# A change to a kernel

A Trainium2 kernel in raw Bass. Each change is traced through the code before it is run; then its result is given, and at the end why.

## The inputs

From the reference program:

~~~python
D_MODEL = 1024
BATCH = 1
SEQ = 256
DEPTH = 2
DEC_BATCH = 1
DEC_SEQ = 64
PAST_LEN = 512
CHUNK = 64
N_A_LAYERS = DEPTH // 2
N_B_LAYERS = DEPTH - N_A_LAYERS
N_DENSE = (DEPTH + 1) // 2
N_MOE = DEPTH // 2
GDN_HEADS = 8
GDN_DK = 128
GDN_DV = 128
GDN_QK_W = GDN_HEADS * GDN_DK
GDN_V_W = GDN_HEADS * GDN_DV
GDN_CONV_DIM = 2 * GDN_QK_W + GDN_V_W
GDN_IN_W = GDN_CONV_DIM + GDN_V_W + 2 * GDN_HEADS
CONV_W = 4
FOX_HEADS = 16
FOX_HEAD_DIM = D_MODEL // FOX_HEADS
FOX_W = FOX_HEADS * FOX_HEAD_DIM
KV_PROJ_W = 2 * FOX_W + FOX_HEADS
Q_BLOCK = 128
D_FF = 2816
N_EXPERTS = 8
TOP_K = 2
D_FF_EXPERT = 2816
NORM_EPS = 1e-6
kernel_name = "yoco_gdn_fox_stream_step"
~~~

The reference program's inputs, by name, type and shape:

~~~text
x_prompt: float32 [1, 256, 1024]
x_sample: float32 [1, 64, 1024]
c_prompt: float32 [1, 1024]
c_sample: float32 [1, 1024]
cache_k: float32 [1, 512, 16, 64]
cache_v: float32 [1, 512, 16, 64]
cache_logf: float32 [1, 512, 16]
state_delta: float32 [1, 1, 8, 128, 128]
state_conv: float32 [1, 1, 3, 3072]
ada_w: float32 [2, 1024, 6144]
ada_b: float32 [2, 6144]
pre_mix_g: float32 [2, 1024]
post_mix_g: float32 [2, 1024]
pre_ffn_g: float32 [2, 1024]
post_ffn_g: float32 [2, 1024]
gdn_w_in: float32 [1, 1024, 4112]
gdn_conv_w: float32 [1, 4, 3072]
gdn_a_log: float32 [1, 8]
gdn_dt_bias: float32 [1, 8]
gdn_o_gain: float32 [1, 128]
gdn_w_out: float32 [1, 1024, 1024]
kv_norm_g: float32 [1024]
kv_ada_w: float32 [1024, 2048]
kv_ada_b: float32 [2048]
kv_w: float32 [1024, 2064]
kv_b_f: float32 [16]
fox_w_q: float32 [1, 1024, 1024]
fox_w_o: float32 [1, 1024, 1024]
ffn_w_gate: float32 [1, 1024, 2816]
ffn_w_up: float32 [1, 1024, 2816]
ffn_w_down: float32 [1, 2816, 1024]
moe_router_w: float32 [1, 1024, 8]
moe_router_b: float32 [1, 8]
moe_w_gate: float32 [1, 8, 1024, 2816]
moe_w_up: float32 [1, 8, 1024, 2816]
moe_w_down: float32 [1, 8, 2816, 1024]
~~~

## The kernel

This version passes the check below. Parts that the changes do not touch are left out, as marked.

~~~python
import numpy as np
import concourse.bass as bass
import concourse.mybir as mybir
from concourse.alu_op_type import AluOpType as ALU
from contextlib import ExitStack
F32 = mybir.dt.float32
F32R = mybir.dt.float32r
I32 = mybir.dt.int32
U32 = mybir.dt.uint32
ACT = mybir.ActivationFunctionType
AX = mybir.AxisListType
P = 128
D = 1024
KT = D // P
TP, TS = 256, 64
T = TP + TS
STREAMS = ((0, TP), (TP, TS))
TOKEN_TILES = ((0, 128), (128, 128), (256, 64))
# ... lines 19 to 24 left out
FH, FD = 16, 64
# ... lines 26 to 31 left out
SPL = 3
# ... lines 33 to 43 left out
    def __init__(self, sem):
        self.sem, self.n = sem, 0
    def take(self, count):
        before = self.n
        self.n += count
        return before
class Serial:
    def __init__(self, sem):
        self.sem, self.n = sem, 0
# ... lines 53 to 86 left out
        _, name, k0, kts, c0, n = UP[j]
# ... lines 88 to 126 left out
    before = {first["ffn_up"]: ADA_EARLY, first["kv_w"]: ADA_EARLY + 1}
# ... lines 128 to 137 left out
class Kernel:
    def __init__(self, nc, ctx, i, o):
# ... lines 140 to 147 left out
        sb = self.sb
        self.raw = sb("raw", [P, RAW, SLAB])
        self.x_flat, self.y_flat = sb("xT", [P, 3 * D]), sb("yT", [P, 3 * D])
        self.xT, self.yT = (t[:, 0:KT * T].rearrange("p (k n) -> p k n", k=KT) for t in (self.x_flat, self.y_flat))
        self.x_tok, self.y_tok = (t[:].rearrange("p (t n) -> p t n", t=3) for t in (self.x_flat, self.y_flat))
        self.ident = sb("ident", [P, P])
        self.eps = sb("eps", [P, 1])
        self.ones = sb("ones", [P, P])
        self.tri_incl = sb("tri_incl", [P, P])
        self.tri_strict = sb("tri_strict", [P, P])
# ... lines 158 to 164 stand in the diff
        self.ps = [ctx.enter_context(nc.psum_tensor(f"bank{b}", [P, 512], F32)) for b in range(8)]
        self.raw_full = [self.sem(f"raw_full{s}") for s in range(RAW)]
        self.raw_split = self.sem("raw_split")
        self.hi_ready = self.sem("hi_ready")
        self.split_read = self.sem("split_read")
        self.ada_full = [self.sem(f"ada_full{s}") for s in range(2 * SPL)]
# ... lines 171 to 175 left out
        self.sig = {n: Signal(self.sem(f"mix_{n}")) for n in ("scaled", "added", "squared", "summed", "part", "logs", "root", "coef",
                                                              "times", "by_act", "by_dve", "hi", "lo", "crossed", "grown", "old", "turned", "copied")}
        self.half_copied, self.half_turned = self.sig["copied"].sem, self.sig["turned"].sem
        self.sig["copied"].take(1), self.sig["turned"].take(1)
        self.rstd = self.x_flat[:, KT * T:KT * T + T]
# ... lines 181 to 187 stand in the diff
        self.late_in = self.sem("late_in")
        self.emptied, self.emptied_count = self.sem("emptied"), 0
        self.GAINS = {"pre_mix": 0, "post_mix": 16, "pre_ffn": 32, "post_ffn": 48, "kv": 64}
    def sb(self, name, shape, dt=F32):
        return self.ctx.enter_context(self.nc.sbuf_tensor(name, shape, dt))
    def sem(self, name):
        return self.ctx.enter_context(self.nc.semaphore(name))
    def split_buffers(self, stack, name):
        self.w_hi, self.w_lo = (stack.enter_context(self.nc.sbuf_tensor(f"{part}_{name}", [P, SPL, SLAB], F32R, side="right", align_bytes=128))
# ... lines 197 to 200 left out
    def slab_view(self, t, slot, words, cols, kts, width):
        return t[:, slot, 0:kts * width].rearrange("p (k n) -> p k n", k=kts)[:, :, words:words + cols]
# ... lines 203 to 209 left out
    def load_next(self, sp):
        p = self.loaded
        if p >= RAW:
            kind, n = self.ring[p - RAW]
            sp.wait_ge(self.raw_split if kind == "w" else self.ada_read, n + 1)
# ... lines 215 to 218 left out
        else:
            for words, cols, kts, src in self.slabs[n]:
                width = sum(part[1] for part in self.slabs[n])
                sp.dma_start(self.slab_view(self.raw, p % RAW, words, cols, kts, width), src).then_inc(full, 16)
# ... lines 223 to 242 left out
    def split_lo(self, dve, n):
# ... lines 244 to 246 left out
        w_hi, w_lo = self.halves_of(n)
# ... lines 248 to 277 left out
        for _ in range(min(count, self.ada_total - self.ada_done[eng])):
# ... lines 279 to 316 left out
    def first_pe(self, pe, n):
        part, j = divmod(n, ADA_GROUP // 2)
        block, half = FIRST_BLOCKS[n // 2], n % 2
        bank = (self.ps[0], self.ps[7])[part]
# ... lines 321 to 325 left out
    def first_turn(self, pe, part):
        pe.wait_ge((self.half_copied, self.ada_copied)[part], 1)
        bank = (self.ps[0], self.ps[6])[part]
# ... lines 329 to 334 left out
    def first_dve(self, dve, part):
        dve.wait_ge((self.half_turned, self.ada_turned)[part], 1)
        bank, blocks = (self.ps[0], self.ps[6])[part], slice(part, 4, 2)
# ... lines 338 to 341 left out
    def three(self, pe, out, w_hi, w_lo, x_hi, x_lo, start, stop):
        pe.matmul(out, w_hi, x_hi, start=start, stop=False)
        pe.matmul(out, w_hi, x_lo, start=False, stop=False)
        return pe.matmul(out, w_lo, x_hi, start=False, stop=stop)
    def store(self, eng, q, dst, src):
        eng.dma_start(dst, src).then_inc(self.stores[q], 16)
        self.n_store[q] += 16
    def x_normed(self, kt, s):
        return self.ps[1 + kt // 2][:, kt % 2 * TP:kt % 2 * TP + TP] if s == 0 else self.ps[5][:, kt * TS:(kt + 1) * TS]
    def gain(self, name, layer=0):
        c = self.GAINS[name] + KT * layer
        return self.vec_b[:, c:c + KT]
    def mod_tiles(self, layer, which):
        c = which * KT + (layer * (N_ADA + 2 * KT))
        return self.mod[:, c:c + KT, :]
SH_M, SC_M, GT_M, SH_F, SC_F, GT_F = range(6)
KV_MOD = N_ADA
def setup_phase(k):
    nc, i = k.nc, k.i
    x_tok = k.y_tok
    with nc.sbuf_tensor("row_squares", [P, D], F32) as row_squares, \
# ... lines 363 to 366 left out
            nc.sbuf_tensor("x_squares", [P, 3], F32) as ss, nc.sbuf_tensor("x_diag", [P, 3, P], F32) as diag, \
            nc.semaphore("rows_in") as rows_in, nc.semaphore("first_in") as first_in, nc.semaphore("x_root") as root, nc.semaphore("x_diag_ready") as diag_ready, \
            nc.semaphore("small_in") as small_in, nc.semaphore("const_ready") as const_ready, \
            nc.semaphore("turned") as turned, nc.semaphore("copied") as copied, \
            nc.semaphore("c_cleared") as cleared, nc.semaphore("c_ready") as cond_ready, nc.Block() as block:
# ... lines 372 to 379 left out
        def other(dst, src):
            late.append((dst, src))
# ... lines 382 to 391 left out
        rows(rows_a[48:64], i["kv_ada_b"].rearrange("(r c) -> r c", c=P))
        rows(rows_a[64:112], i["ada_b"][1].rearrange("(r c) -> r c", c=P))
# ... lines 394 to 400 stand in the diff
        for dst, name in ((k.a_log, "gdn_a_log"), (k.dt_bias, "gdn_dt_bias")):
            for c in range(2):
                other(dst[:, H * c:H * c + H], i[name][0].partition_broadcast(P))
            for part in range(2):
                other(dst[TS * part:TS * part + TS, 2 * H:GC], i[name][0, 4 * part:4 * part + 4].partition_broadcast(TS))
        turns = [([rows_b[:]], 89, k.vec_b[:].unsqueeze(1), 89)]
        for t, (t0, nt) in enumerate(TOKEN_TILES):
# ... lines 408 to 415 left out
        def _(sp):
            for n in range(ADA_GROUP // 2):
                k.ada_load(sp, n)
            k.load_through(sp, ADA_GROUP // 2)
# ... lines 420 to 446 left out
        def _(pe):
            def turn(n):
                ins, width, _, _ = turns[n]
                if n >= 2:
                    pe.wait_ge(copied, n - 1)
                for q, src in enumerate(ins):
                    last = pe.transpose(k.ps[6 + n % 2][:, q * width:(q + 1) * width], src, k.ident[0:src.shape[0], 0:src.shape[0]])
                last.then_inc(turned, 1)
# ... lines 455 to 475 left out
        def _(act):
# ... lines 477 to 495 left out
            run(act.activation(ss[:], ss[:], ACT.Ln, scale=1.0 / D, bias=k.eps[:]))
            act.activation(ss[:], ss[:], ACT.Exp, scale=-0.5).then_inc(root, 1)
            k.first_act(act, 0)
            k.ahead_hi(act, 0)
# ... lines 500 to 505 stand in the diff
            for rs in (slice(0, TS), slice(TS, P)):
# ... lines 507 to 513 stand in the diff
                src = k.ps[6 + n % 2][:, 0:len(ins) * width].rearrange("p (q n) -> p q n", n=inner)
                dve.tensor_copy(dst, src).then_inc(copied, 1)
            for n in range(n_first):
# ... lines 517 to 523 left out
            dve.wait_ge(copied, len(turns))
# ... lines 525 to 529 left out
class Renewal:
    def __init__(self, k, gain, scale, shift, halves=True, residual=True, router=False):
        self.k, self.gain, self.scale, self.shift, self.hi, self.lo = k, gain, scale, shift, None, None
# ... lines 533 to 535 left out
        take = {n: s.take for n, s in k.sig.items()}
# ... lines 537 to 550 left out
        sig = self.k.sig
# ... lines 552 to 558 left out
        k, sig = self.k, self.k.sig
# ... lines 560 to 565 left out
        k, sig = self.k, self.k.sig
# ... lines 567 to 599 left out
        for kt in range(self.n_act):
# ... lines 601 to 606 left out
        for kt in range(self.n_act, KT):
            self.scale_dve(dve, kt)
    def act(self, act):
        k, sig = self.k, self.k.sig
# ... lines 611 to 621 left out
        for kt in range(1, KT):
# ... lines 623 to 628 left out
        k, sig = self.k, self.k.sig
# ... lines 630 to 649 left out
        for kt in range(self.n_act, KT):
            self.scale_dve(dve, kt)
        for kt in range(4, KT):
# ... lines 653 to 665 left out
    def __init__(self, k, src, hi, lo):
        self.k, self.src, self.hi, self.lo = k, src, hi, lo
        self.hi0, self.lo0 = k.sig["hi"].take(KT), k.sig["lo"].take(KT)
# ... lines 669 to 673 left out
        for kt in range(KT):
            act.activation(self.hi[:, kt, :], self.src[:, kt, :], ACT.Copy).then_inc(self.k.sig["hi"].sem, 1)
    def dve(self, dve):
        for kt in range(KT):
            dve.wait_ge(self.k.sig["hi"].sem, self.hi0 + kt + 1)
            dve.tensor_tensor(self.lo[:, kt, :], self.src[:, kt, :], self.hi[:, kt, :], ALU.subtract).then_inc(self.k.sig["lo"].sem, 1)
def mixed_phase(k, n0, n_slabs, n_k, x_hi, x_lo, gate, gain, sums, renewal, row_out=None, modulation=False):
    nc, sig = k.nc, k.sig
    groups = n_slabs // len(n_k)
    emptied, emptied0 = k.emptied, k.emptied_count
    k.emptied_count += 2 * KT
    take = {n: sig[n].take for n in sig}
# ... lines 686 to 694 left out
        grown = (sums[:, 4, 0:T], sums[:, 5, 0:T])
# ... lines 696 to 713 left out
            def bank_free(tile):
                if tile >= 6:
                    pe.wait_ge(emptied, emptied0 + 2 * (tile - 5))
            def old_sums():
                pe.wait_ge(sig["old"].sem, old0 + 2 * KT - 1)
# ... lines 719 to 727 left out
            def aside(s, step):
                if s == n_slabs - 1 and step == n_k[-1]:
                    old_sums()
                begin_modulation(s, step)
            dense_tiles(k, pe, n0, n_slabs, n_k, x_hi, x_lo, k.ps[0:6], bank_free, half_done=sig["part"].sem, aside=aside)
            modulate(1)
            pe.wait_ge(sig["summed"].sem, summed0 + KT - 2)
            pe.matmul(sum_bank, k.ones[:], y_sum, start=True, stop=False)
            pe.wait_ge(sig["squared"].sem, squared0 + KT)
            pe.matmul(sum_bank, k.ones[:], k.squares[:, (KT - 1) % 2, :], start=False, stop=True).then_inc(sig["part"].sem, 1)
            modulate(1)
            pe.wait_ge(sig["crossed"].sem, crossed0 + KT)
            pe.matmul(cross_bank, k.ones[:], cross_sum, start=True, stop=True)
            pe.wait_ge(sig["grown"].sem, grown0 + KT - 1)
            pe.matmul(grown_bank, k.ones[:], grown_sum, start=True, stop=True).then_inc(sig["part"].sem, 1)
# ... lines 743 to 748 left out
                    act.wait_ge(sig["part"].sem, part0 + 1)
# ... lines 750 to 752 left out
                    act.wait_ge(sig["summed"].sem, summed0 + t - 2)
                if t == 0:
                    act.wait_ge(sig["old"].sem, old0 + 2 * KT - 1)
                act.activation(y_sum if t == 0 else k.squares[:, t % 2, :], bank[:, 0:T], ACT.Square).then_inc(sig["squared"].sem, 1)
# ... lines 757 to 760 left out
                    act.wait_ge(sig["grown"].sem, grown0 + t - 2)
# ... lines 762 to 768 left out
                act.activation(k.yT[:, kt, :] if kt else old_sum, k.xT[:, kt, :], ACT.Square).then_inc(sig["old"].sem, 1)
# ... lines 770 to 778 left out
            act.wait_ge(sig["part"].sem, part0 + 2)
            run(act.activation(r_y, sum_bank, ACT.Ln, scale=1.0 / D, bias=k.eps[:]))
            act.activation(r_y, r_y, ACT.Exp, scale=-0.5).then_inc(sig["root"].sem, 1)
            act.wait_ge(sig["crossed"].sem, crossed0 + KT + 1)
# ... lines 783 to 789 left out
                    dve.wait_ge(sig["squared"].sem, squared0 + t + 1)
                    if t >= 2:
                        dve.wait_ge(sig["summed"].sem, summed0 + t - 1)
                    dve.tensor_tensor(y_sum, y_sum, k.squares[:, t % 2, :], ALU.add).then_inc(sig["summed"].sem, 1)
                dve.wait_ge(emptied, emptied0 + 2 * t + 1)
                if t == 0:
                    dve.tensor_tensor(cross_sum, k.yT[:, t, :], k.xT[:, t, :], ALU.mult).then_inc(sig["crossed"].sem, 1)
                else:
                    dve.wait_ge(sig["crossed"].sem, crossed0 + t)
                    run(dve.tensor_tensor(cross, k.yT[:, t, :], k.xT[:, t, :], ALU.mult))
                    dve.tensor_tensor(cross_sum, cross_sum, cross, ALU.add).then_inc(sig["crossed"].sem, 1)
# ... lines 801 to 803 left out
                        dve.wait_ge(sig["grown"].sem, grown0 + t - 1)
                    dve.tensor_tensor(grown_sum, grown_sum, grown[t % 2], ALU.add).then_inc(sig["grown"].sem, 1)
# ... lines 806 to 819 left out
                        dve.wait_ge(sig["old"].sem, old0 + KT + kt - 1)
                        dve.tensor_tensor(old_sum, old_sum, k.yT[:, kt, :], ALU.add).then_inc(sig["old"].sem, 1)
# ... lines 822 to 825 left out
            dve.wait_ge(sig["part"].sem, part0 + 3)
# ... lines 827 to 830 left out
            dve.tensor_scalar(cross, cross, 0.0, None, ALU.max).then_inc(sig["crossed"].sem, 1)
            run(add_grown(k, dve, slice(0, 2)))
def dense_tiles(k, pe, n0, n_slabs, n_k, x_hi, x_lo, banks, bank_free, x_ready=None, aside=None, half_done=None):
# ... lines 834 to 837 left out
        w_hi, w_lo = (k.half_view(half, 256, n_k[g]) for half in k.halves_of(m))
# ... lines 839 to 872 left out
    nc, n0, n_slabs = k.nc, k.first["w_in"], 16
# ... lines 874 to 881 left out
            nc.semaphore("rows_kept") as rows_kept, nc.sbuf_tensor("gate_a", [P, 2, GC], F32) as ta, \
# ... lines 883 to 888 left out
        def _(sp):
            for n in range(n0 + 3, n0 + n_slabs):
                if n == n0 + RAW + 1:
                    for dst, src in k.late:
                        sp.dma_start(dst, src).then_inc(k.late_in, 16)
                k.load_through(sp, k.at(n))
        @block.tensor
        def _(pe):
            def bank_free(tile):
                if tile - 6 >= QKV_T:
                    pe.wait_ge(z_ready, tile - 5 - QKV_T)
                elif tile >= 6:
                    pe.wait_ge(xp_ready, tile - 5)
# ... lines 902 to 991 left out
                                      k.gain("pre_mix")[:, tiles].unsqueeze(2).to_broadcast([P, KT // 2, 2]), ALU.mult))
# ... lines 993 to 1027 left out
        def _(pool):
            for t in range(QKV_T):
                if t >= 4:
                    pool.wait_ge(conv_done, t - 3)
                pool.memset(xp[:, t % 4, 0:3], 0.0)
                pool.tensor_copy(xp[:, t % 4, TP + 3:TP + 6], k.conv_cols[:, t, 4:7]).then_inc(xp_ctx, 1)
                pool.wait_ge(xp_ready, t + 1)
                pool.tensor_copy(last_rows[:, t, 0:3], xp[:, t % 4, TP:TP + 3])
                pool.tensor_copy(last_rows[:, t, 3:6], xp[:, t % 4, T + 3:T + 6]).then_inc(rows_kept, 1)
# ... lines 1037 to 1039 left out
    sig = k.sig
    squared, squared0 = sig["squared"].sem, sig["squared"].take(pieces)
    summed, summed0 = sig["summed"].sem, sig["summed"].take(pieces)
# ... lines 1043 to 1047 left out
        def _(sp):
            for n in range(ADA_GROUP, ADA_GROUP + 2 * SPL):
                k.ada_load(sp, n)
        @block.scalar
        def _(act):
            act.preload_act_table_set(LOG_EXP)
            for j in range(pieces):
                act.wait_ge(summed, summed0 + j + 1)
                act.activation(inv[:, j, :], k.ps[1 + j % 4][:], ACT.Ln, bias=k.eps[:]).then_inc(logs, 1)
            for j in range(pieces):
                act.wait_ge(logs, logs0 + j + 1)
                act.activation(inv[:, j, :], inv[:, j, :], ACT.Exp, scale=-0.5).then_inc(root, 1)
            k.ada_act(act, 5)
        @block.tensor
        def _(pe):
            for j in range(pieces):
                pe.wait_ge(squared, squared0 + j + 1)
                if j >= 4:
                    pe.wait_ge(logs, logs0 + j - 3)
                pe.matmul(k.ps[1 + j % 4][:], k.ones[:], sq[:, j % 4, :], start=True, stop=True).then_inc(summed, 1)
            k.ada_pe(pe, 5)
# ... lines 1069 to 1081 left out
def delta_phase(k, qkv, lnb, g, oT, z_silu, hi, lo, last_rows):
# ... lines 1083 to 1088 left out
    with ExitStack() as mem:
        def sb(name, shape):
            return mem.enter_context(nc.sbuf_tensor(name, shape, F32))
# ... lines 1092 to 1105 left out
        gc_sum, nb_ready, gcol_exp, ug_ready, rows_done = (sem(n) for n in (
            "gc_sum", "nb_ready", "gcol_exp", "ug_ready", "rows_done"))
# ... lines 1108 to 1117 left out
        sig = k.sig
        squared, squared0 = sig["squared"].sem, sig["squared"].take(5)
        gated, gated0 = sig["added"].sem, sig["added"].take(5)
        summed, summed0 = sig["summed"].sem, sig["summed"].take(5)
# ... lines 1122 to 1127 left out
        block = mem.enter_context(nc.Block())
        b = k.ps
        U = (0, 1, 2)
        S = 2
# ... lines 1132 to 1157 left out
        def by64(bank, nh=H):
# ... lines 1159 to 1222 left out
            def turn(u, src, banks):
                for h in range(H):
                    if u < S:
                        last = pe.transpose(by128(banks[h // 4])[:, h % 4, :], src[:, h, :], k.ident[:])
                    else:
                        rs, j = part_of(h)
                        last = pe.matmul(by128(banks[0])[rs, j, :], src[:, h, :], k.ident[:], start=True, stop=True)
                return last
# ... lines 1231 to 1564 left out
        def _(act):
# ... lines 1566 to 1646 left out
            def high(n):
                act.wait_ge(scaled, scaled0 + n + 1)
                act.activation(piece(hi, n), piece(oT, n), ACT.Copy).then_inc(hi_done, 1)
# ... lines 1650 to 1669 left out
def copy_phase(k, n0, n_slabs, n_k, x_hi, x_lo, dst, scale=1.0, renewal=None, rows=None, caches=None, modulation=False):
    nc = k.nc
    groups = n_slabs // len(n_k)
    emptied, emptied0 = k.emptied, k.emptied_count
    k.emptied_count += 2 * groups
    with nc.Block() as block:
        @block.sync
        def _(sp):
            if caches is not None:
# ... lines 1679 to 1685 stand in the diff
        @block.tensor
        def _(pe):
# ... lines 1688 to 1693 stand in the diff
                        None if renewal is None else (lambda kt: renewal.high_ready(pe, kt), lambda kt: renewal.ready(pe, kt)),
                        aside=modulated(k, pe) if modulation else rows.turns(pe) if rows is not None else None)
        @block.scalar
        def _(act):
            def finish(group):
                act.wait_ge(k.split_read, n0 + (group + 1) * len(n_k))
                for t in (2 * group, 2 * group + 1):
                    act.activation(dst[:, t, :], k.ps[t % 6][:, 0:T], ACT.Copy, scale=scale).then_inc(emptied, 1)
# ... lines 1702 to 1707 stand in the diff
                k.ahead_hi(act, n0 + s + AHEAD)
                if s == 0 and modulation:
                    k.ada_act(act, ADA_GROUP + 1)
            finish(groups - 1)
        @block.gpsimd
        def _(pool):
            if caches is not None:
                renewal.ready(pool, KT - 1)
                caches.pool(pool)
# ... lines 1717 to 1730 left out
def ffn_up_phase(k, h_hi, h_lo, a_hi, a_lo, renewal):
    nc, n0, n_slabs = k.nc, k.first["ffn_up"], FT
    with nc.sbuf_tensor("gate_silu", [P, 2, T], F32) as gs, \
            nc.semaphore("gate_ready") as gate_ready, nc.semaphore("a_ready") as a_ready, \
            nc.semaphore("a_hi_ready") as hi_ready, nc.semaphore("a_lo_ready") as lo_ready, nc.Block() as block:
        a32 = (k.rstd, k.y_flat[:, KT * T:KT * T + T])
        @block.sync
        def _(sp):
            k.load_through(sp, k.at(n0 + n_slabs - 1) + RAW)
        @block.tensor
        def _(pe):
            def bank_free(tile):
                if tile >= 6:
                    pe.wait_ge(a_ready, (tile - 6) // 2 + 1)
            k.ada_pe(pe, 1)
            dense_tiles(k, pe, n0, n_slabs, [KT], h_hi, h_lo, k.ps[0:6], bank_free,
                        (lambda kt: renewal.high_ready(pe, kt), lambda kt: renewal.ready(pe, kt)), aside=modulated(k, pe))
        @block.scalar
        def _(act):
# ... lines 1750 to 1754 left out
            def high(f):
                act.wait_ge(a_ready, f + 1)
                act.activation(a_hi[:, f, :], a32[f % 2], ACT.Copy).then_inc(hi_ready, 1)
# ... lines 1758 to 1770 left out
        def _(dve):
# ... lines 1772 to 1782 left out
            for s in range(n_slabs):
# ... lines 1784 to 1787 left out
                    k.ada_dve(dve, ADA_GROUP + 1)
                if s >= 1:
# ... lines 1790 to 1800 stand in the diff
        turned, turned0 = k.sig["turned"].sem, k.sig["turned"].take(8)
# ... lines 1802 to 1807 stand in the diff
        def turn_bank(n):
            return k.ps[7 - n % 2]
        @block.sync
        def _(sp):
            k.load_through(sp, k.at(n0 + n_slabs - 1) + RAW)
            sp.wait_ge(ready, 1)
            k.store(sp, 0, k.o["logf"][0][0].rearrange("(t p) h -> p t h", p=P), logf[:, 0:2, :])
            k.store(sp, 0, k.o["logf"][1][0], logf[0:TS, 2, :])
            sp.wait_ge(sums_kept, 1)
            sp.dma_start(neg_far, neg_rows[0:FH, TP:TP + PAST]).then_inc(caches_in, 16)
        @block.tensor
        def _(pe):
# ... lines 1820 to 1826 left out
            def sums(n):
                if n == 0:
                    pe.wait_ge(ready, 1)
                    pe.wait_ge(copied, copied0 + 4)
                if n < 2:
                    rows(own_sums[:, n * P:(n + 1) * P], prompt_wide, n)
                elif n < 6:
# ... lines 1834 to 1839 stand in the diff
                elif n == 1:
                    pe.wait_ge(pre, 1)
                elif n == 4:
# ... lines 1843 to 1845 left out
                t, half = divmod(n, 2)
                for q in range(4):
# ... lines 1848 to 1898 stand in the diff
            def copy(n):
                t, half = divmod(n, 2)
                dve.wait_ge(turned, turned0 + n + 1)
                dve.tensor_copy(k_past_t[:, 4 * half:4 * half + 4, t * P:(t + 1) * P],
                                turn_bank(n)[:].rearrange("p (q n) -> p q n", q=4)).then_inc(copied, 1)
            run(dve.memset(logf[:], 0.0))
            run(dve.memset(wide, 0.0))
            dve.wait_ge(caches_in, 32)
# ... lines 1907 to 1909 left out
            dve.wait_ge(lf_done, 1)
# ... lines 1911 to 1923 left out
            dve.wait_ge(sums_done, 1)
            dve.tensor_scalar(neg_rows[:, 0:TP], own_sums[:, 0:TP], -1.0, None, ALU.mult)
            dve.tensor_scalar(neg_rows[:, TP + PAST:TP + KEYS_S], own_sums[:, TP:T], -1.0, None, ALU.mult)
            dve.tensor_scalar(neg_rows[:, TP:TP + PAST], past_sums[:, 0:PAST], -1.0, None, ALU.mult).then_inc(sums_kept, 1)
# ... lines 1928 to 1930 left out
KEYS_S = PAST + TS
class FarBias:
    def __init__(self, space, far, first, rest):
        self.space = space.rearrange("p t (h n) -> p (t h) n", n=PAST)
        self.far = far.rearrange("(p two) n -> two p n", two=2)
        self.first, self.rest = first, rest
# ... lines 1937 to 1942 left out
        for part, rs in enumerate((slice(0, FD), slice(FD, P))):
            sp.dma_start(self.space[rs, c0:c0 + p1 - p0, :],
                         self.far[part, p0:p1, :].unsqueeze(0).to_broadcast([FD, p1 - p0, PAST])).then_inc(arrived, 16)
    def ready(self, dve, p):
        if p == 0:
# ... lines 1948 to 1956 stand in the diff
        t, half = divmod(n, 2)
        t0, nt = TOKEN_TILES[t]
        if n >= 2:
            pe.wait_ge(self.copied, self.copied0 + n - 1)
        for q in range(4):
            last = pe.transpose(self.k.ps[6 + n % 2][0:nt, q * P:(q + 1) * P], self.k_new[:, 4 * half + q, t0:t0 + nt], self.k.ident[:])
        last.then_inc(self.turned, 1)
    def dve(self, dve, n):
        t, half = divmod(n, 2)
        nt = TOKEN_TILES[t][1]
        dve.wait_ge(self.turned, self.turned0 + n + 1)
        dve.tensor_copy(self.k_rows[0:nt, t, half * 512:(half + 1) * 512], self.k.ps[6 + n % 2][0:nt, :]).then_inc(self.copied, 1)
# ... lines 1969 to 1974 stand in the diff
    def store(self, sp, name, rows):
        k, o = self.k, self.k.o
        k.store(sp, 0, o[name][0][0].rearrange("(t p) h d -> p t (h d)", p=P), rows[:, 0:2, :])
# ... lines 1978 to 1983 stand in the diff
        self.far_bias.load(sp, 2, FPAIRS, self.far_bias.rest)
FPAIRS = FH // 2
C_NEW = 6 * P
C_PAST = C_NEW + TS
SCORES = C_PAST + PAST
T_PAST, T_NEW = 6 * P, 6 * P + PAST
def attention_phase(k, qT, k_new, k_past, v_new, v_past, caches_in, neg_rows, far_bias, mask, o_hi, o_lo, slots, cleared_in, n_next):
    nc = k.nc
    with ExitStack() as mem:
        def sb(name, shape):
            return mem.enter_context(nc.sbuf_tensor(name, shape, F32))
        def sem(name):
            return mem.enter_context(nc.semaphore(name))
        sc, zero, zeroed = sb("scores", [P, 3, SCORES]), sb("zero_row", [P, D]), sem("zeroed")
# ... lines 1998 to 2000 left out
        turned, turned_copied, mixed = sem("p_turned"), sem("p_copied"), sem("mixed")
# ... lines 2002 to 2012 left out
        def _(sp):
            sp.wait_ge(caches_in, 80)
            sp.dma_start(v_past[:], k.i["cache_v"][0].rearrange("(t p) h d -> p t (h d)", p=P)).then_inc(caches_in, 16)
            sp.wait_ge(far_bias.rest, 32)
            sp.wait_ge(zeroed, 1)
            sp.dma_start(slots.rearrange("(n p) d -> p n d", p=P),
                         zero[:].unsqueeze(1).to_broadcast([P, NE * SLOTS // P, D])).then_inc(cleared_in, 16)
            sp.wait_ge(cleared_in, 48)
        @block.gpsimd
        def _(pool):
            pool.memset(zero[:], 0.0).then_inc(zeroed, 1)
        @block.tensor
        def _(pe):
# ... lines 2026 to 2046 left out
            def turn(p):
                pe.wait_ge(normed, p + 1)
                s = sc[:, p % 3, :]
                for part in range(2):
                    for j in range(3):
                        pe.transpose(b[4 + part][:, j * P:(j + 1) * P], s[:, (3 * part + j) * P:(3 * part + j + 1) * P], k.ident[:])
                for j in range(PAST // P):
                    pe.transpose(b[6][:, j * P:(j + 1) * P], s[:, C_PAST + j * P:C_PAST + (j + 1) * P], k.ident[:])
                pe.transpose(b[5][0:TS, 3 * P:4 * P], s[:, C_NEW:C_PAST], k.ident[:]).then_inc(turned, 1)
# ... lines 2056 to 2100 left out
                def take(out, scores, bias, so_far, lowest):
                    return dve.tensor_tensor_reduce(out, scores, bias, -1.0, so_far, ALU.add, ALU.min, lowest)
# ... lines 2103 to 2182 left out
    def __init__(self, k, past_k, past_logf, mask, v_new, caches_in):
        self.k, self.past_k, self.past_logf, self.mask, self.v_new, self.caches_in = k, past_k, past_logf, mask, v_new, caches_in
# ... lines 2185 to 2202 left out
    def sb(name, shape, dt=F32):
        return mem.enter_context(nc.sbuf_tensor(name, shape, dt))
# ... lines 2205 to 2428 left out
            def turn(r, e, c):
                pe.wait_ge(a_done, silus(r, e, c) + 1)
                if e or c >= 2:
                    pe.wait_ge(a_lo_done, silus(r, e, c) - 1)
                for q in range(CHUNKS[c][1] // P):
                    last = pe.transpose(TB[c % 2][:, q * P:(q + 1) * P], a32[:, c % 2, q * P:(q + 1) * P], k.ident[:])
                last.then_inc(turned, 1)
# ... lines 2436 to 2663 left out
            def keep(r, e):
                dve.wait_ge(k.split_read, r * ROUND_SLABS + (n0 + (e + 1) * EXPERT_SLABS))
                if e >= 2:
                    dve.wait_ge(out_sent[e % 2], sent(r, e))
                dve.tensor_copy(out[:, e % 2, 512:1024], DB[1][:]).then_inc(out_high, 1)
# ... lines 2669 to 2732 left out
    def __init__(self, k, done):
        self.k, self.done = k, done
        self.sums = k.wlf[:, 1, 0:4]
        self.scaled0, self.whole0, self.root0 = (k.sig[n].take(c) for n, c in (("scaled", 3), ("added", 3), ("root", 3)))
        self.told, self.told0 = k.sig["squared"].sem, k.sig["squared"].take(6)
        self.summed, self.summed0 = k.sig["summed"].sem, k.sig["summed"].take(2)
        self.squared, self.squared0 = k.sig["logs"].sem, k.sig["logs"].take(1)
        self.gated, self.gated0 = k.sig["times"].sem, k.sig["times"].take(3)
        self.junk = k.raw[:, 0:2, :].rearrange("p a n -> p (a n)")[:, 0:3 * D].rearrange("p (t n) -> p t n", t=3)
        self.rows = k.raw[:, 2:4, :].rearrange("p a n -> p (a n)")[:, 0:3 * D].rearrange("p (t n) -> p t n", t=3)
# ... lines 2743 to 2797 left out
def build(nc, i, o):
    ctx = ExitStack()
    with ctx:
        k = Kernel(nc, ctx, i, o)
        squares = ctx.enter_context(ExitStack())
        k.squares = squares.enter_context(nc.sbuf_tensor("squares", [P, 3, T], F32))
# ... lines 2804 to 2821 left out
        with ExitStack() as gdn:
            def sb(name, shape, dt=F32):
                return gdn.enter_context(nc.sbuf_tensor(name, shape, dt))
# ... lines 2825 to 2833 left out
            with nc.sbuf_tensor("lnb", [P, GC], F32) as lnb, nc.sbuf_tensor("g", [P, GC], F32) as g:
                with ExitStack() as s:
                    h32 = k.yT
                    h_hi, h_lo = parts(s, "h_mix0")
# ... lines 2838 to 2854 left out
        with ExitStack() as s:
            a_hi, a_lo = parts(s, "ffn_act", FT)
            with ExitStack() as s2:
                h_hi, h_lo = parts(s2, "h_ffn0")
# ... lines 2859 to 2861 left out
            mixed_phase(k, k.first["ffn_down"], 12, [8, 8, 6], a_hi, a_lo, k.mod_tiles(0, GT_F), k.gain("post_ffn", 0),
                        s.enter_context(nc.sbuf_tensor("ffn_sums", [P, 6, T], F32)), to_kv, modulation=True)
        slots = nc.dram_tensor("slot_rows_far", (NE * SLOTS, D), F32).ap()
        with ExitStack() as s:
            def sb(name, shape, dt=F32):
                return s.enter_context(nc.sbuf_tensor(name, shape, dt))
            h_hi, h_lo = parts(s, "h_one")
            cleared_in = s.enter_context(nc.semaphore("cleared_in"))
            k_new, v_new = sb("k_new", [P, KT, T]), sb("v_new", [P, 3, D])
            neg_rows, neg_far = sb("neg_rows", [P, TP + KEYS_S]), nc.dram_tensor("neg_rows_far", (FH, PAST), F32).ap()
# ... lines 2872 to 2887 stand in the diff
            sb("past_place", [P, 2 * SLAB])
            halves = sb("w_early", [P, 2, SLAB], F32R)
            k.placed[n_o] = (halves[:, 0, :], halves[:, 1, :])
            k.split_limit = n_o + 1
            with ExitStack() as s2:
                v_past = s2.enter_context(nc.sbuf_tensor("v_past", [P, PAST // P, D], F32))
# ... lines 2894 to 2898 left out
        with ExitStack() as s:
            def sb(name, shape, dt=F32):
                return s.enter_context(nc.sbuf_tensor(name, shape, dt))
# ... lines 2902 to 2904 left out
            scattered_in, y_in = s.enter_context(nc.semaphore("scattered_in")), [s.enter_context(nc.semaphore(f"y_in{t}")) for t in range(3)]
            k.x_tok, k.y_tok = k.y_tok, k.x_tok
            moe_phase(k, s, to_router, k.yT, h_tok, row, w, idx_f, idx, rounds, slots, scattered_in, y_in,
                         Final(k, s.enter_context(nc.semaphore("y_done"))), s.enter_context(nc.semaphore("gates_ready")))
# ... lines 2909 to 2917 left out
~~~

## The check

Each version is built for the chip and then run in the instruction-level simulator with its race detector on. The run must end, and the outputs must be finite and agree with the reference within bounds. A version can fail by a data race, a semaphore race, a deadlock, NaN or inf, wrong values, a read of memory that it has not written, or a refusal by the build. The simulator fills memory that was never written with NaN and refuses most reads of bytes that still belong to an earlier tile. The race detector takes semaphore waits and drains, with what follows from them, as order. Queue order serves between TensorE's matmuls and transposes, except in the row-tile case below; on another engine it does not order a compute instruction's write after an earlier compute instruction's read, whatever the distance. It also counts as data races, when nothing orders them, two engines on one PSUM bank and 32-partition quadrant, reads included; two matmuls from different row tiles of one tiling mode into one bank and quadrant; and two Pool instructions in which different Q7 cores both read or both write the same 16 partitions, the cores being counted from each operand's start partition. A wait on an engine's compute instruction covers its earlier compute instructions. Most reads of SBUF or PSUM bytes last written under another tensor's name are refused, padding included.

## Change 1, to the kernel above

~~~diff
--- before.py
+++ after.py
@@ -158,7 +158,8 @@
         self.mod = sb("mod", [P, 2 * N_ADA + 2 * KT, 2])
         self.vec_b = sb("vec_b", [P, 89])
         self.coef = sb("coef", [P, KT, 2])
-        self.wlf = sb("wlf", [P, KT, FH])
+        self.wlf_pad = sb("wlf", [P, KT + 1, FH])
+        self.wlf = self.wlf_pad[:, 0:KT, :]
         self.w_router = sb("w_router", [P, KT, NE])
         self.b_router = sb("b_router", [P, NE])
         self.b_forget = sb("b_forget", [P, FH])
@@ -181,7 +182,8 @@
         self.coef_next = sb("coef_next", [P, KT, 2])
         self.router_by_coef = sb("router_by_coef", [P, KT, 2, NE])
         self.vec_a = self.x_flat[:, KT * T + T + 8:KT * T + T + 120]
-        self.ada_sum = self.x_flat[:, KT * T + T + 120:KT * T + T + 128]
+        self.row_sum = self.x_flat[:, KT * T + T + 120:KT * T + T + 136]
+        self.ada_sum = self.row_sum[:, 0:8]
         self.mask = self.y_flat[:, KT * T:KT * T + 2 * P]
         self.stores = [self.sem("stores")]
         self.n_store = [0]
@@ -394,7 +396,7 @@
         rows(conv_rows[:, 0, :], i["gdn_conv_w"][0].rearrange("t (q c) -> (t q) c", c=P))
         rows(conv_rows[0:3 * QKV_T, 1, :], i["state_conv"][0, 0].rearrange("t (q c) -> (t q) c", c=P))
         other(k.wba[:], i["gdn_w_in"][0].rearrange("(k p) n -> p k n", p=P)[:, :, 4 * D:GDN_IN])
-        other(k.wlf[:], i["kv_w"].rearrange("(k p) n -> p k n", p=P)[:, :, 2 * D:2 * D + FH])
+        other(k.wlf, i["kv_w"].rearrange("(k p) n -> p k n", p=P)[:, :, 2 * D:2 * D + FH])
         other(k.w_router[:], i["moe_router_w"][0].rearrange("(k p) n -> p k n", p=P))
         other(k.b_router[:], i["moe_router_b"][0].partition_broadcast(P))
         other(k.b_forget[:], i["kv_b_f"].partition_broadcast(P))
@@ -500,6 +502,7 @@
         @block.vector
         def _(dve):
             dve.memset(ss[:], 1.0)
+            dve.memset(k.wlf_pad[:, KT, :], 0.0)
             dve.memset(k.c_pad[:], 0.0).then_inc(cleared, 1)
             dve.wait_ge(const_ready, 1)
             run = k.dve_chain.on(dve)
@@ -507,7 +510,7 @@
                 last = dve.tensor_copy(k.tri_half[rs, :], k.tri_incl[rs, rs])
             run(last)
             dve.tensor_scalar(k.neg_mask[:], k.tri_half[:], 1.0, -MASKED, ALU.subtract, ALU.mult)
-            dve.tensor_reduce(k.ada_sum[:], k.ident[:].rearrange("p (j c) -> p c j", c=32)[:, 0:8, :], AX.X, ALU.add)
+            dve.tensor_reduce(k.row_sum[:], k.ident[:].rearrange("p (j c) -> p c j", c=32)[:, 0:FH, :], AX.X, ALU.add)
             def copy(n):
                 ins, width, dst, inner = turns[n]
                 dve.wait_ge(turned, n + 1)
@@ -1679,7 +1682,6 @@
                 caches.sp(sp)
             if rows is not None:
                 rows.far_bias.load(sp, 0, 2, rows.far_bias.first)
-                rows.store(sp, "v", rows.v_new)
             k.load_through(sp, k.at(n0 + n_slabs - 1) + RAW)
             if rows is not None:
                 rows.sp(sp)
@@ -1688,6 +1690,8 @@
             def bank_free(tile):
                 if tile >= 6:
                     pe.wait_ge(emptied, emptied0 + tile - 5)
+                if rows is not None:
+                    rows.values.bank_free(pe, tile)
             if modulation:
                 k.ada_pe(pe, 1)
             dense_tiles(k, pe, n0, n_slabs, n_k, x_hi, x_lo, k.ps[0:6], bank_free,
@@ -1702,6 +1706,9 @@
             if renewal is not None:
                 renewal.act(act)
             k.ahead_hi(act, n0 + AHEAD - 1)
+            if rows is not None:
+                rows.values.keep(act, KT - 2)
+                rows.values.keep(act, KT - 1)
             for s in range(n_slabs):
                 if s >= 1 and s % len(n_k) == 0:
                     finish(s // len(n_k) - 1)
@@ -1790,11 +1797,12 @@
                     low(s - 1)
             product(n_slabs - 1)
             low(n_slabs - 1)
-def value_phase(k, h_hi, h_lo, h32, v_new, logf, past_logf, neg_rows, neg_far, past_k, k_past_t, caches_in, query):
+def value_phase(k, h_hi, h_lo, h32, v_new, logf, past_logf, neg_rows, neg_far, past_k, k_past_t, caches_in, query, turns):
     nc, n0, n_slabs = k.nc, k.first["kv_w2"], 4
     emptied, emptied0 = k.emptied, k.emptied_count
-    k.emptied_count += n_slabs
+    k.emptied_count += 2 * n_slabs
     with nc.sbuf_tensor("lf_t", [P, 3, FH], F32) as lt, \
+            nc.semaphore("lf_rows_done") as rows_done, nc.semaphore("lf_rows_kept") as rows_kept, \
             nc.semaphore("lf_done") as lf_done, nc.semaphore("lf_pre") as pre, nc.semaphore("lf_ln") as ln_ready, \
             nc.semaphore("lf_ready") as ready, nc.semaphore("sums_done") as sums_done, nc.semaphore("sums_kept") as sums_kept, \
             nc.Block() as block:
@@ -1802,6 +1810,8 @@
         copied, copied0 = k.sig["copied"].sem, k.sig["copied"].take(8)
         wide = k.squares[:].rearrange("p a n -> p (a n)")[:, 0:7 * P].rearrange("p (t n) -> p t n", n=P)
         logits = k.ps[6][:, 0:3 * FH].rearrange("p (t h) -> p t h", h=FH)
+        lf_rows, forget = k.ps[7][:, 0:T], k.wlf_pad[:].rearrange("p k h -> p (k h)")
+        lf_kept = neg_rows[:, 0:T]
         own_sums, past_sums = k.ps[6][:, 0:T], k.ps[7]
         prompt_wide = [(wide[:, 4, :], P), (wide[:, 5, :], P)]
         sample_wide = [(wide[:, t, :], P) for t in range(PAST // P)] + [(wide[0:TS, 6, :], TS)]
@@ -1834,6 +1844,18 @@
                     rows(past_sums[:, (n - 2) * P:(n - 1) * P], sample_wide, n - 2)
                 elif n == 6:
                     rows(own_sums[:, TP:T], sample_wide, 4).then_inc(sums_done, 1)
+            def forget_rows(part):
+                for q in range(4):
+                    kt = 4 * part + q
+                    last = pe.matmul(lf_rows[32 * q:32 * q + 32, :], forget[:, FH * kt:FH * kt + 32], h32[:, kt, :], start=(part == 0),
+                                     stop=(part == 1))
+                if part:
+                    last.then_inc(rows_done, 1)
+            def forget_logits():
+                pe.wait_ge(rows_kept, 1)
+                for t, (t0, nt) in enumerate(TOKEN_TILES):
+                    last = pe.matmul(logits[0:nt, t, :], lf_kept[:, t0:t0 + nt], k.row_sum, start=True, stop=True)
+                last.then_inc(lf_done, 1)
             def turn(n):
                 if n == 0:
                     pe.wait_ge(caches_in, 32)
@@ -1848,51 +1870,53 @@
                     last = pe.transpose(turn_bank(n)[:, q * P:(q + 1) * P], past_k[:, t, (4 * half + q) * P:(4 * half + q + 1) * P],
                                         k.ident[:])
                 last.then_inc(turned, 1)
-            for s in range(n_slabs):
-                m = n0 + s
-                pe.wait_ge(k.raw_split, m + 1)
-                if s >= 2:
-                    pe.wait_ge(emptied, emptied0 + s - 1)
-                w_hi = k.slab_view(k.w_hi, m % SPL, 0, 256, KT, 256)
-                w_lo = k.slab_view(k.w_lo, m % SPL, 0, 256, KT, 256)
-                for t, (t0, nt) in enumerate(TOKEN_TILES):
-                    for kt in range(KT):
-                        x_hi, x_lo = h_hi[:, kt, t0:t0 + nt], h_lo[:, kt, t0:t0 + nt]
-                        last = k.three(pe, k.ps[3 * (s % 2) + t][0:nt, 0:256], x_hi, x_lo, w_hi[:, kt, :], w_lo[:, kt, :],
-                                       start=(kt == 0), stop=(kt == KT - 1))
-                        if t == 2 and kt == KT - 1:
-                            last.then_inc(k.split_read, 1)
-                        step = t * KT + kt
-                        if s == 0:
-                            last = pe.matmul(logits[0:nt, t, :], h32[:, kt, t0:t0 + nt], k.wlf[:, kt, :], start=(kt == 0),
-                                             stop=(kt == KT - 1))
-                            if t == 2 and kt == KT - 1:
-                                last.then_inc(lf_done, 1)
-                        elif s == 2 and step % 3 == 2:
-                            sums(step // 3)
-                        elif s % 2 and step % 6 == 5:
-                            turn(4 * (s // 2) + step // 6)
+            def bank_free(tile):
+                if tile >= 4:
+                    pe.wait_ge(emptied, emptied0 + tile - 3)
+            def aside(s, step):
+                if s == 0 and step in (1, 3):
+                    forget_rows(step // 2)
+                elif s == 0 and step == KT + 6:
+                    forget_logits()
+                if s >= 1 and step in (5, 9):
+                    turns.pe(pe, 2 * s - 2 + (step == 9))
+                if s == 2 and step % 2 == 0:
+                    sums(step // 2)
+                elif s % 2 and step % 4 == 3:
+                    turn(4 * (s // 2) + step // 4)
+            dense_tiles(k, pe, n0, n_slabs, [KT], h_hi, h_lo, k.ps[0:4], bank_free, aside=aside)
         @block.scalar
         def _(act):
             run = k.act_chain.on(act)
             def finish(s):
                 act.wait_ge(k.split_read, n0 + s + 1)
-                for t, (t0, nt) in enumerate(TOKEN_TILES):
-                    last = act.activation(v_new[0:nt, t, s * 256:(s + 1) * 256], k.ps[3 * (s % 2) + t][0:nt, 0:256], ACT.Copy)
-                last.then_inc(emptied, 1)
+                if s == n_slabs - 1:
+                    act.wait_ge(sums_done, 1)
+                for t in (2 * s, 2 * s + 1):
+                    turns.take(act, t, k.ps[t % 4]).then_inc(emptied, 1)
             k.ahead_hi(act, n0 + AHEAD - 1)
             for s in range(n_slabs):
                 if s >= 1:
                     finish(s - 1)
                 k.ahead_hi(act, n0 + s + AHEAD)
+                if s == 0:
+                    act.wait_ge(rows_done, 1)
+                    act.activation(lf_kept, lf_rows, ACT.Copy).then_inc(rows_kept, 1)
                 if s == 1:
                     act.wait_ge(pre, 1)
                     run(act.activation(lt[:], logf[:], ACT.Abs))
                     run(act.activation(lt[:], lt[:], ACT.Exp, scale=-1.0))
                     act.activation(lt[:], lt[:], ACT.Ln, bias=1.0).then_inc(ln_ready, 1)
+                if s >= 1:
+                    turns.keep(act, 2 * s - 2)
+                    turns.keep(act, 2 * s - 1)
                 if s == 2:
                     query.early_act(act)
             finish(n_slabs - 1)
+        @block.gpsimd
+        def _(pool):
+            pool.wait_ge(turns.turned, 2 * n_slabs - 2)
+            pool.memset(v_new[TS:P, 2, 3 * 256:D], 0.0)
         @block.vector
         def _(dve):
             run = k.dve_chain.on(dve)
@@ -1948,9 +1972,37 @@
             dve.wait_ge(self.first, 80)
         elif p == 2:
             dve.wait_ge(self.rest, 32)
+class ValueRows:
+    def __init__(self, k, v_new, turned, kept):
+        self.k, self.v_new, self.turned, self.kept = k, v_new, turned, kept
+        spare = k.squares[:].rearrange("p a n -> p (a n)")
+        self.by_column = [(v_new[:, j % 2, 3 * 256:D], v_new[:, 2, 3 * 256 + P * (j % 2):3 * 256 + P * (j % 2) + TS]) for j in range(KT - 2)]
+        self.by_column += [(spare[:, T * j:T * j + TP], spare[:, T * j + TP:T * j + T]) for j in range(2)]
+    def bank(self, j):
+        return self.k.ps[4 + j % 2]
+    def take(self, act, j, bank):
+        prompt, sample = self.by_column[j]
+        if 2 <= j < KT - 2:
+            act.wait_ge(self.turned, j - 1)
+        act.activation(prompt, bank[:, 0:TP], ACT.Copy)
+        return act.activation(sample, bank[:, TP:T], ACT.Copy)
+    def pe(self, pe, j):
+        prompt, sample = self.by_column[j]
+        if j >= 2:
+            pe.wait_ge(self.kept, j - 1)
+        for t in range(2):
+            pe.transpose(self.bank(j)[:, t * P:(t + 1) * P], prompt[:, t * P:(t + 1) * P], self.k.ident[:])
+        pe.transpose(self.bank(j)[0:TS, TP:TP + P], sample, self.k.ident[:]).then_inc(self.turned, 1)
+    def keep(self, act, j):
+        act.wait_ge(self.turned, j + 1)
+        act.activation(self.v_new[:, 0:2, P * j:P * j + P], self.bank(j)[:, 0:TP].rearrange("p (t n) -> p t n", n=P), ACT.Copy)
+        act.activation(self.v_new[0:TS, 2, P * j:P * j + P], self.bank(j)[0:TS, TP:TP + P], ACT.Copy).then_inc(self.kept, 1)
+    def bank_free(self, pe, tile):
+        if 4 <= tile < 6:
+            pe.wait_ge(self.kept, KT - 5 + tile)
 class KeyRows:
-    def __init__(self, k, k_new, k_rows, v_new, far_bias):
-        self.k, self.k_new, self.k_rows, self.v_new, self.far_bias = k, k_new, k_rows, v_new, far_bias
+    def __init__(self, k, k_new, k_rows, values, far_bias):
+        self.k, self.k_new, self.k_rows, self.values, self.far_bias = k, k_new, k_rows, values, far_bias
         self.turned, self.copied = k.sig["turned"].sem, k.sig["copied"].sem
         self.turned0, self.copied0 = k.sig["turned"].take(6), k.sig["copied"].take(6)
     def pe(self, pe, n):
@@ -1969,6 +2021,8 @@
     def turns(self, pe):
         at = {(0, 2 * KT - 1): (0, 1), (1, 3): (2,), (1, 6): (3,), (1, 12): (4,), (1, 2 * KT - 1): (5,)}
         def after(s, step):
+            if s == 0 and step in (2, 4):
+                self.values.pe(pe, KT - 3 + step // 2)
             for n in at.get((s, step), ()):
                 self.pe(pe, n)
         return after
@@ -1978,6 +2032,8 @@
         k.store(sp, 0, o[name][1][0].rearrange("p h d -> p (h d)"), rows[0:TS, 2, :])
     def sp(self, sp):
         k = self.k
+        sp.wait_ge(self.values.kept, KT)
+        self.store(sp, "v", self.values.v_new)
         sp.wait_ge(self.copied, self.copied0 + 6)
         self.store(sp, "k", self.k_rows)
         sp.wait_ge(k.stores[0], k.n_store[0])
@@ -2872,16 +2928,17 @@
             mask = k.mask
             past_logf, logf = sb("past_logf", [P, PAST // P, FH]), sb("logf", [P, 3, FH])
             caches_in = s.enter_context(nc.semaphore("caches_in"))
+            values = ValueRows(k, v_new, s.enter_context(nc.semaphore("values_turned")), s.enter_context(nc.semaphore("values_kept")))
             past = s.enter_context(ExitStack())
             past_k, k_past = (past.enter_context(nc.sbuf_tensor(name, [P, 2 * SLAB], F32)) for name in ("past_k", "k_past_t"))
             past_k, k_past = past_k[:].rearrange("p (t n) -> p t n", n=D), k_past[:].rearrange("p (k n) -> p k n", n=PAST)
             copy_phase(k, k.first["kv_w"], 4, [KT], h_hi, h_lo, k_new, renewal=to_kv.into(h_hi, h_lo),
                        caches=Caches(k, past_k, past_logf, mask, v_new, caches_in), modulation=True)
             value_phase(k, h_hi, h_lo, k.yT, v_new, logf, past_logf, neg_rows, neg_far, past_k, k_past, caches_in,
-                        Renewal(k, k.gain("pre_mix", 1), k.mod_tiles(1, SC_M), k.mod_tiles(1, SH_M), False, False))
+                        Renewal(k, k.gain("pre_mix", 1), k.mod_tiles(1, SC_M), k.mod_tiles(1, SH_M), False, False), values)
             far_bias = FarBias(past_k[:], neg_far, caches_in, cleared_in)
             copy_phase(k, k.first["w_q"], 4, [KT], h_hi, h_lo, k.yT, scale=FD ** -0.5, renewal=Halves(k, k.yT, h_hi, h_lo),
-                       rows=KeyRows(k, k_new, past_k[:, 0:3, :], v_new, far_bias))
+                       rows=KeyRows(k, k_new, past_k[:, 0:3, :], values, far_bias))
             split.close()
             past.close()
             n_o = k.first["w_o"]
~~~

### Trace

1. Hunks in order.
   - `wlf` becomes `wlf_pad` [P, 9, 16] with view `k.wlf`.
   - `row_sum` is x_flat 3000..3016, with `ada_sum` its first 8 columns.
   - The load goes to `k.wlf`, the pad is memset, and the reduce widens to 16 columns.
   - `copy_phase` moves the "v" store into `rows.sp`, adds `values.bank_free`, and adds keep(6) and keep(7).
   - `value_phase` counts 8 `emptied` and adds `rows_done` and `rows_kept`. `forget_rows` goes to bank 7, `forget_logits` to bank 6. Products go through `dense_tiles` on banks 0..3, transposes through `turns.pe` on banks 4 and 5, and Act does take and keep. Pool clears v_new[64:128, 2, 768:1024].
   - `ValueRows` is new, `KeyRows` takes `values`, and the caller adds `values_turned` and `values_kept`.

2. Pad and sums. `forget[:, FH*kt:FH*kt+32]` at kt=7 is columns 112..144 of 9*16 = 144, so it fits. Columns 128..143 are the pad, written by `dve.memset(k.wlf_pad[:, KT, :], 0.0)` in setup. `row_sum` ends at 3016 of 3072. The reduce gives 1 at p = 32j + c for c < 16, so rows 16..31 of each quadrant are multiplied by zero. These are finite, because h32 and the weights are. Unprinted users of x_flat 3008..3016 cannot be checked.

3. Does the accumulation in `lf_rows` hold? Part 0 has kt 0..3 in quadrants 0..3 with start=True, and part 1 has kt 4..7 with start=False. The Trainium skill (PSUM) says a start clears the bank only on the quadrants written, so quadrant 1's start leaves quadrant 0 intact. Each quadrant gets two terms. The width 320 fits a bank. The three logits groups are single matmuls with start=True, and clearing bits keeps data, so they stand.

4. Bank 7 and bank 6 handover. PE writes bank 7, `last.then_inc(rows_done, 1)`, Act waits and copies with `rows_kept`, and PE waits for it at (0, 14). turn(0), at (1, 3), writes bank 7 after that. turn(1), at (1, 7), writes bank 6 after `pe.wait_ge(pre, 1)`. Act reaches `rows_done` after two `ahead_hi` calls. Their waits and AHEAD are left out, so a cycle there is not shown. neg_rows[:, 0:T] is rewritten by DVE only behind `sums_done`, an increment PE makes long after its logits matmuls.

5. Counts. `emptied` gets two per slab, 8 in all, equal to `2 * n_slabs`. bank_free(4) waits for 1, (5) for 2, (6) for 3, (7) for 4: the right values for four banks. `sums(step // 2)` gives n = 0..7 at s=2, where 7 does nothing. turn gives 0..3 at s=1 and 4..7 at s=3. The inner modulus of `dense_tiles` is left out.

6. Staging, from take to pe. take(0) writes v_new[:, 0, 768:1024] and v_new[:, 2, 768:832] on Act, inside finish(0), behind `act.wait_ge(k.split_read, n0 + s + 1)`, which is the end of slab 0. Its increment is `emptied`. PE reads those bytes in `turns.pe(pe, 0)` at (1, 5). Which wait orders the read after the write? `ValueRows.pe` waits only `if j >= 2: pe.wait_ge(self.kept, j - 1)`, so nothing for j=0.

7. Other PE waits before (1, 5). Slab 1 covers tiles 2 and 3, and `if tile >= 4` gives no `emptied` wait. (0, 14) waited for `rows_kept`, which Act issues in s=0, before finish(0). turn(0) at (1, 3) waits for `caches_in`, a DMA count. The weight wait inside `dense_tiles` is unseen, but the high half of slab n0+1 is made by Act at the latest in its s=0 trip by `k.ahead_hi(act, n0 + s + AHEAD)`, again before finish(0) for any AHEAD of at least 1. So no printed wait reaches take(0). pe(1) at (1, 9) adds only `pre`, which DVE raises after `lf_done`, still unconnected to take(1).

8. Could only the first trip be exposed? Middle trip: pe(2) at (2, 5) needs take(2), which finish(1) issues in Act's s=2 trip. PE has waited for `kept >= 1`, meaning keep(0) from the s=1 trip, and for `emptied >= emptied0 + 1` at tile 4, meaning take(0). take(2) is the third `emptied`. sums(0) at (2, 0) waits for `ready` and four `copied`, both DVE increments; DVE's input from Act there is `ln_ready`, s=1 trip. pe(3) waits for `kept >= 2` and `emptied >= 2` but needs 4. Last trip: pe(4) needs `emptied` 5; tile 6 waited for 3 and `kept` for 3. pe(5) needs 6; tile 7 waited for 4. Each read needs a count of `emptied` that its waits do not reach.

9. The reverse direction does have a wait: take(2) has `act.wait_ge(self.turned, j - 1)`, that is turned >= 1, so reuse of the staging is guarded. Banks 4 and 5 are guarded too: pe(2) waits for keep(0), and keep(j) waits for `turned >= j + 1`. Only write before read is left open.

10. Consequence on Pool. `pool.wait_ge(turns.turned, 6)` stands for pe(5) done, but pe(5) does not follow take(5). The memset is on partitions 64..127 of v_new[.., 2, 768:1024] while take(5) writes all 128 partitions of columns 896..960, so that pair is unordered as well.

11. Columns 6 and 7. take(6) and take(7) write squares 0..640 after `act.wait_ge(sums_done, 1)`, PE's last read of `wide`. pe(6) and pe(7) come in the next block, at (0, 2) and (0, 4). keep(6) and keep(7) write columns 768..1023 after `turned` 7 and 8, and `bank_free` at tiles 4 and 5 waits for `kept` 7 and 8. The store waits for `kept` 8. These close. Whether the query renewal touches squares is in left-out lines.

12. Weighing. Steps 6 to 8 show Act writes of v_new staging read by PE with no order between them, on every schedule, met first at slab 1 step 5. Act likely finishes in time in the simulated run, since six steps of three 320-column matmuls precede the read, so the values may be right while the detector still objects. The Pool pair of step 10 comes later. Hidden lines of `dense_tiles` could rescue it only with a wait that reaches take(0), which `bank_free` does not give. Forecast: a data race on v_new between the Act copy and the PE transpose.

Verdict before the run: it fails with a data race (chance of passing: 8 in 100).

### Result

The version failed with a data race.

~~~text
RaceCondition: Single-core race (core 0)
READ(v_new) without proper synchronization with prior op WRITE(v_new) which is Activation instruction #519, but this READ is only synchronized with Activation instructions through #518.
Prior Instruction I-7688 : ACT Activation wait:S[split_read]>=59 out=[dt.float32@v_new_set+768:[[3072, 128], [1, 256]]] in=[dt.float32@bank0_set:[[512, 128], [1, 256]], 0, 1, 0] func=ActivationFunctionType.Copy 
Current Instruction I-7472 :  PE Matmult out=[dt.float32@bank4_set:[[512, 128], [1, 128]]] in=[dt.float32@ident_set:[[128, 128], [1, 128]], dt.float32@v_new_set+768:[[3072, 128], [1, 128]]] start_tensor_calc=True stop_tensor_calc=True is_transpose=True tile_size=(128, 128) tile_position=(0, 0) 
~~~

## Trying a fix

Steps 6 to 8 found it: Activation #519 (I-7688) is take(0), copying bank0 into v_new+768 after split_read>=59, and I-7472 is pe(0), transposing those bytes into bank4, synchronized only through #518. Each pe(j) needs emptied0 + j + 1, which also orders step 10's Pool write.

~~~diff
--- before.py
+++ after.py
@@ -1880,4 +1880,5 @@
                     forget_logits()
                 if s >= 1 and step in (5, 9):
+                    pe.wait_ge(emptied, emptied0 + 2 * s - 1 + (step == 9))
                     turns.pe(pe, 2 * s - 2 + (step == 9))
                 if s == 2 and step % 2 == 0:
~~~

The six waits ask for counts 1 to 6, each raised by the second copy of take(j). finish(s - 1) needs only the end of slab s - 1 and earlier transposes, so the printed waits form no cycle, and Pool's wait for six turns now follows take(5). The new risk is slab 3: take(4) comes after query.early_act, whose left-out waits could depend on DVE copies behind turn(7). That seems unlikely, though a second race could still show. Chance of passing: 86 in 100.

The patched version stopped with an error in the simulator.

~~~text
RuntimeError: Attempt to wait on semaphore #151 rows_ready but uncleared and last updated by c_cleared
~~~

### A second try, on top of the first

The v_new race no longer shows; another fault does. The message says that rows_ready waits on semaphore #151, which c_cleared of setup_phase incremented and nothing cleared. rows_ready is created in left-out lines. The change adds four semaphores: lf_rows_done, lf_rows_kept, values_turned and values_kept. Likely they exhaust the fresh numbers, so that a later phase receives a setup number still holding its count. A repair can restore the number of semaphores created. The signals grown and old appear in print only in mixed_phase, no call of which stands between the making of ValueRows and w_q, and Signal.take supplies bases. PE's row increment precedes its turns, and Act's precedes its keeps, so each can be the first of nine on one signal.

~~~diff
--- before.py
+++ after.py
@@ -1803,5 +1803,4 @@
     k.emptied_count += 2 * n_slabs
     with nc.sbuf_tensor("lf_t", [P, 3, FH], F32) as lt, \
-            nc.semaphore("lf_rows_done") as rows_done, nc.semaphore("lf_rows_kept") as rows_kept, \
             nc.semaphore("lf_done") as lf_done, nc.semaphore("lf_pre") as pre, nc.semaphore("lf_ln") as ln_ready, \
             nc.semaphore("lf_ready") as ready, nc.semaphore("sums_done") as sums_done, nc.semaphore("sums_kept") as sums_kept, \
@@ -1851,7 +1850,7 @@
                                      stop=(part == 1))
                 if part:
-                    last.then_inc(rows_done, 1)
+                    last.then_inc(turns.turned, 1)
             def forget_logits():
-                pe.wait_ge(rows_kept, 1)
+                pe.wait_ge(turns.kept, turns.kept0)
                 for t, (t0, nt) in enumerate(TOKEN_TILES):
                     last = pe.matmul(logits[0:nt, t, :], lf_kept[:, t0:t0 + nt], k.row_sum, start=True, stop=True)
@@ -1902,6 +1901,6 @@
                 k.ahead_hi(act, n0 + s + AHEAD)
                 if s == 0:
-                    act.wait_ge(rows_done, 1)
-                    act.activation(lf_kept, lf_rows, ACT.Copy).then_inc(rows_kept, 1)
+                    act.wait_ge(turns.turned, turns.turned0)
+                    act.activation(lf_kept, lf_rows, ACT.Copy).then_inc(turns.kept, 1)
                 if s == 1:
                     act.wait_ge(pre, 1)
@@ -1917,5 +1916,5 @@
         @block.gpsimd
         def _(pool):
-            pool.wait_ge(turns.turned, 2 * n_slabs - 2)
+            pool.wait_ge(turns.turned, turns.turned0 + 2 * n_slabs - 2)
             pool.memset(v_new[TS:P, 2, 3 * 256:D], 0.0)
         @block.vector
@@ -1977,4 +1976,5 @@
     def __init__(self, k, v_new, turned, kept):
         self.k, self.v_new, self.turned, self.kept = k, v_new, turned, kept
+        self.turned0, self.kept0 = k.sig["grown"].take(KT + 1) + 1, k.sig["old"].take(KT + 1) + 1
         spare = k.squares[:].rearrange("p a n -> p (a n)")
         self.by_column = [(v_new[:, j % 2, 3 * 256:D], v_new[:, 2, 3 * 256 + P * (j % 2):3 * 256 + P * (j % 2) + TS]) for j in range(KT - 2)]
@@ -1985,5 +1985,5 @@
         prompt, sample = self.by_column[j]
         if 2 <= j < KT - 2:
-            act.wait_ge(self.turned, j - 1)
+            act.wait_ge(self.turned, self.turned0 + j - 1)
         act.activation(prompt, bank[:, 0:TP], ACT.Copy)
         return act.activation(sample, bank[:, TP:T], ACT.Copy)
@@ -1991,15 +1991,15 @@
         prompt, sample = self.by_column[j]
         if j >= 2:
-            pe.wait_ge(self.kept, j - 1)
+            pe.wait_ge(self.kept, self.kept0 + j - 1)
         for t in range(2):
             pe.transpose(self.bank(j)[:, t * P:(t + 1) * P], prompt[:, t * P:(t + 1) * P], self.k.ident[:])
         pe.transpose(self.bank(j)[0:TS, TP:TP + P], sample, self.k.ident[:]).then_inc(self.turned, 1)
     def keep(self, act, j):
-        act.wait_ge(self.turned, j + 1)
+        act.wait_ge(self.turned, self.turned0 + j + 1)
         act.activation(self.v_new[:, 0:2, P * j:P * j + P], self.bank(j)[:, 0:TP].rearrange("p (t n) -> p t n", n=P), ACT.Copy)
         act.activation(self.v_new[0:TS, 2, P * j:P * j + P], self.bank(j)[0:TS, TP:TP + P], ACT.Copy).then_inc(self.kept, 1)
     def bank_free(self, pe, tile):
         if 4 <= tile < 6:
-            pe.wait_ge(self.kept, KT - 5 + tile)
+            pe.wait_ge(self.kept, self.kept0 + KT - 5 + tile)
 class KeyRows:
     def __init__(self, k, k_new, k_rows, values, far_bias):
@@ -2034,5 +2034,5 @@
     def sp(self, sp):
         k = self.k
-        sp.wait_ge(self.values.kept, KT)
+        sp.wait_ge(self.values.kept, self.values.kept0 + KT)
         self.store(sp, "v", self.values.v_new)
         sp.wait_ge(self.copied, self.copied0 + 6)
@@ -2930,5 +2930,5 @@
             past_logf, logf = sb("past_logf", [P, PAST // P, FH]), sb("logf", [P, 3, FH])
             caches_in = s.enter_context(nc.semaphore("caches_in"))
-            values = ValueRows(k, v_new, s.enter_context(nc.semaphore("values_turned")), s.enter_context(nc.semaphore("values_kept")))
+            values = ValueRows(k, v_new, k.sig["grown"].sem, k.sig["old"].sem)
             past = s.enter_context(ExitStack())
             past_k, k_past = (past.enter_context(nc.sbuf_tensor(name, [P, 2 * SLAB], F32)) for name in ("past_k", "k_past_t"))
~~~

No semaphore is created beyond those of the passing kernel, so later phases should receive the same numbers as there. Nine increments match nine taken on each signal: one for the rows and eight for columns 0 to 7. The risk is a left-out Renewal or phase that takes grown or old and increments it in between, which would shift the bases and deadlock or race. The printed names make that unlikely, but another hidden fault in the later phases remains possible. Chance of passing: 80 in 100.

The patched version passed the check.

The pass confirms both repairs together. The six waits on `emptied` put each transpose after its copy, which cures the race. Removing four semaphores ends the second fault, but that fresh numbers ran out stays a guess at left-out lines. "Appear in print only in mixed_phase" is not exact: `Kernel` also lists `grown` and `old` in `self.sig`. The patched version was not run on a chip.

## Why change 1 failed

Two rules decide the case.

The first comes from the code's need for semaphores: a PE read of Act's output needs a wait that reaches that write. Before the change Act wrote `v_new` directly from the product banks, and PE read none of it in this phase. The added wait reaches the sample copy, which covers the earlier prompt copy.

The second shows in the simulator's message: a semaphore may not be waited on while it still carries updates made under another name. The Trainium skill's architecture overview gives 256 hardware semaphores per NeuronCore, so a kernel with many phases has a limited supply. The kernel passed with its own number of semaphores, and passes again once the four extra ones are gone. Why that one was handed on lies in left-out lines.

A chip is exposed to the first fault: the same page says that engines run in parallel and that unsynchronized access to the same memory is a real hazard. Whether stale bytes would be read there was not run.

The trace in hindsight. The forecast of a data race was right. Steps 6 and 7 decided it.

Step 8's finding holds: `pe(2)` to `pe(5)` need counts 3 to 6 of `emptied`, raised by `take(2)` to `take(5)`, while the tile waits give at most 2 in slab 2 and at most 4 in slab 3. The runs did not test those later pairs alone. Step 10's Pool pair against `take(5)` also holds on the printed lines. The patched version orders it, since `pe(5)` waits for `emptied0 + 6` before it raises the signal that Pool waits for.

The trace counted the increments of the new semaphores but did not weigh how many semaphores the kernel creates. The second fault lay there, behind the race, and the first try's forecast did not name it either.

Steps 4, 7 and 11 leaned on left-out lines for `ahead_hi`, the raising of `pre` and the query renewal. Step 12's guess about timing fits the report, which names the Act copy as the prior instruction and the PE transpose as the current one; the values were not compared. The pass removes the doubt in step 4 about a cycle in the patched version, and the first try's doubt about `query.early_act`.

To carry over. When results are staged through a buffer for another engine to transpose, check both directions separately: a wait that guards reuse of the buffer or of its bank does not order the first read after the write. Run j=0 and j=1 by hand, where guards of the form `if j >= 2` or `if tile >= 4` do nothing. Count the new semaphores as well: in a kernel with many phases, an existing signal adds none, if its base is taken in the order of its increments.
